# Two-layer pool/attention/FFN block in raw Bass: reordering of the last gate trip on ScalarE and VectorE, plus three VectorE waits on its own earlier work

A Trainium2 kernel in raw Bass, reviewed for correctness before it was run.

## The reference

~~~python
import jax, jax.numpy as jnp
from jax import lax
import numpy as np
D_MODEL = 1024
BATCH = 1
SEQ = 512
DEPTH = 2
CHUNK = 64
EPS = 1e-6
POOL_WINDOWS = (2, 4, 8, 16)
N_POOL_GROUPS = len(POOL_WINDOWS)
POOL_WIDTH = D_MODEL // 2
POOL_GROUP = POOL_WIDTH // N_POOL_GROUPS
HEAD_DIM = 64
N_Q_HEADS = 8
N_KV_HEADS = 2
GQ = N_Q_HEADS // N_KV_HEADS
Q_WIDTH = N_Q_HEADS * HEAD_DIM
KV_WIDTH = N_KV_HEADS * HEAD_DIM
WINDOW = 128
WINDOW_CHUNKS = WINDOW // CHUNK
ROPE_THETA = 10000.0
IN_WIDTH = POOL_WIDTH + Q_WIDTH + 2 * KV_WIDTH
N_BRANCHES = 2
D_FF = ((8 * D_MODEL // 3 + 255) // 256) * 256
kernel_name = "hybrid_pool_swa_sink_gated_block"
def rmsnorm(x, g):
    xf = x.astype(jnp.float32)
    y = xf * lax.rsqrt(jnp.mean(xf * xf, axis=-1, keepdims=True) + EPS)
    return (y * g.astype(jnp.float32)).astype(x.dtype)
def rope(t, pos):
    half = HEAD_DIM // 2
    freqs = ROPE_THETA ** (-jnp.arange(half, dtype=jnp.float32) / half)
    ang = pos.astype(jnp.float32)[:, None] * freqs[None, :]
    cos = jnp.cos(ang)[None, :, None, :]
    sin = jnp.sin(ang)[None, :, None, :]
    tf = t.astype(jnp.float32)
    t1, t2 = tf[..., :half], tf[..., half:]
    out = jnp.concatenate([t1 * cos - t2 * sin, t2 * cos + t1 * sin], axis=-1)
    return out.astype(t.dtype)
def multiscale_pool(u, w_group, scale):
    B, S, _ = u.shape
    uf = u.astype(jnp.float32).reshape(B, S, N_POOL_GROUPS, POOL_GROUP)
    c = jnp.pad(jnp.cumsum(uf, axis=1), ((0, 0), (1, 0), (0, 0), (0, 0)))
    t = jnp.arange(S)
    outs = []
    for g, w in enumerate(POOL_WINDOWS):
        start = jnp.maximum(t + 1 - w, 0)
        cg = c[:, :, g, :]
        total = cg[:, 1:] - jnp.take(cg, start, axis=1)
        cnt = (t + 1 - start).astype(jnp.float32)
        outs.append(total / cnt[None, :, None])
    pooled = jnp.stack(outs, axis=2) - uf
    y = jnp.einsum('bsgc,gcd->bsgd', pooled.astype(u.dtype), w_group)
    return y.reshape(B, S, POOL_WIDTH) * scale
def swa_sink_attention(q, k, v, sinks):
    B, S = q.shape[:2]
    n_chunks = S // CHUNK
    band_len = WINDOW_CHUNKS * CHUNK
    qc = q.reshape(B, n_chunks, CHUNK, N_KV_HEADS, GQ, HEAD_DIM)
    def band(t):
        tc = t.reshape(B, n_chunks, CHUNK, N_KV_HEADS, HEAD_DIM)
        tp = jnp.pad(tc, ((0, 0), (WINDOW_CHUNKS - 1, 0), (0, 0), (0, 0), (0, 0)))
        return jnp.concatenate([tp[:, i:i + n_chunks] for i in range(WINDOW_CHUNKS)], axis=2)
    kb, vb = band(k), band(v)
    s = jnp.einsum('bcqhgd,bckhd->bchgqk', qc, kb,
                   preferred_element_type=jnp.float32) * (HEAD_DIM ** -0.5)
    key_chunk = (jnp.arange(n_chunks)[:, None] - (WINDOW_CHUNKS - 1)
                 + jnp.arange(band_len)[None, :] // CHUNK)
    valid = (key_chunk >= 0)[None, :, None, None, None, :]
    s = jnp.where(valid, s, -jnp.inf)
    sink = sinks.astype(jnp.float32).reshape(N_KV_HEADS, GQ)[None, None, :, :, None, None]
    m = jnp.maximum(jnp.max(s, axis=-1, keepdims=True), sink)
    p = jnp.exp(s - m)
    p = p / (jnp.sum(p, axis=-1, keepdims=True) + jnp.exp(sink - m))
    o = jnp.einsum('bchgqk,bckhd->bcqhgd', p.astype(v.dtype), vb)
    return o.reshape(B, S, Q_WIDTH)
def setup_inputs(seed: int = 0) -> dict:
    key = jax.random.key(seed)
    ks = jax.random.split(key, 18)
    f32 = jnp.float32
    nrm = lambda k, shape, fan_in: jax.random.normal(k, shape, f32) * (fan_in ** -0.5)
    gain = lambda k, shape: 1.0 + 0.02 * jax.random.normal(k, shape, f32)
    return {
        "x": jax.random.normal(ks[0], (BATCH, SEQ, D_MODEL), f32),
        "norm_mix": gain(ks[1], (DEPTH, D_MODEL)),
        "w_in": nrm(ks[2], (DEPTH, D_MODEL, IN_WIDTH), D_MODEL),
        "pool_w": nrm(ks[3], (DEPTH, N_POOL_GROUPS, POOL_GROUP, POOL_GROUP), POOL_GROUP),
        "pool_scale": gain(ks[4], (DEPTH, POOL_WIDTH)),
        "w_branch_pool": nrm(ks[5], (DEPTH, POOL_WIDTH, D_MODEL), POOL_WIDTH),
        "w_branch_attn": nrm(ks[6], (DEPTH, Q_WIDTH, D_MODEL), Q_WIDTH),
        "sinks": 0.5 * jax.random.normal(ks[7], (DEPTH, N_Q_HEADS), f32),
        "w_gate": nrm(ks[8], (DEPTH, D_MODEL, N_BRANCHES * D_MODEL), D_MODEL),
        "b_gate": 0.01 * jax.random.normal(ks[9], (DEPTH, N_BRANCHES * D_MODEL), f32),
        "w_out": nrm(ks[10], (DEPTH, D_MODEL, D_MODEL), D_MODEL),
        "norm_ffn": gain(ks[11], (DEPTH, D_MODEL)),
        "w_ffn_gate": nrm(ks[12], (DEPTH, D_MODEL, D_FF), D_MODEL),
        "w_ffn_up": nrm(ks[13], (DEPTH, D_MODEL, D_FF), D_MODEL),
        "w_ffn_down": nrm(ks[14], (DEPTH, D_FF, D_MODEL), D_FF),
        "norm_final": gain(ks[15], (D_MODEL,)),
    }
def reference(x, norm_mix, w_in, pool_w, pool_scale, w_branch_pool, w_branch_attn, sinks,
              w_gate, b_gate, w_out, norm_ffn, w_ffn_gate, w_ffn_up, w_ffn_down, norm_final):
    B, S, _ = x.shape
    pos = jnp.arange(S)
    for l in range(DEPTH):
        h = rmsnorm(x, norm_mix[l])
        proj = h @ w_in[l]
        u = proj[..., :POOL_WIDTH]
        q = proj[..., POOL_WIDTH:POOL_WIDTH + Q_WIDTH].reshape(B, S, N_Q_HEADS, HEAD_DIM)
        k = proj[..., POOL_WIDTH + Q_WIDTH:POOL_WIDTH + Q_WIDTH + KV_WIDTH].reshape(
            B, S, N_KV_HEADS, HEAD_DIM)
        v = proj[..., POOL_WIDTH + Q_WIDTH + KV_WIDTH:].reshape(B, S, N_KV_HEADS, HEAD_DIM)
        a = multiscale_pool(u, pool_w[l], pool_scale[l]) @ w_branch_pool[l]
        q, k = rope(q, pos), rope(k, pos)
        b = swa_sink_attention(q, k, v, sinks[l]) @ w_branch_attn[l]
        gates = jax.nn.sigmoid(h @ w_gate[l] + b_gate[l])
        g_a, g_b = gates[..., :D_MODEL], gates[..., D_MODEL:]
        x = x + (g_a * a + g_b * b) @ w_out[l]
        h2 = rmsnorm(x, norm_ffn[l])
        x = x + (jax.nn.silu(h2 @ w_ffn_gate[l]) * (h2 @ w_ffn_up[l])) @ w_ffn_down[l]
    return rmsnorm(x, norm_final)
_drawn_inputs = setup_inputs
def setup_inputs(seed=0):
    import zlib
    import numpy as np
    out = dict(_drawn_inputs(seed))
    spreads = {}
    factors = {'norm_mix': 3.809,
     'pool_scale': 4.464,
     'sinks': 64.0,
     'b_gate': 8.0,
     'norm_ffn': 3.077,
     'norm_final': 8.195}
    for name, (base, spread) in spreads.items():
        noise = np.random.default_rng([zlib.crc32(name.encode()), seed]).standard_normal(out[name].shape)
        drawn = base * np.exp(spread * noise) if base else spread * noise
        out[name] = __import__('jax').numpy.asarray(drawn.astype(out[name].dtype))
    for name, factor in factors.items():
        out[name] = (out[name] * factor).astype(out[name].dtype)
    return out
~~~

## The kernel before

This version deadlocked:

~~~text
DeadlockException: Deadlock detected!
simulate(): machine quiescent with 8 timeline(s) still parked — deadlock:
  core 0 I-2151: parked on SemWait { wait: SyncWait { sync_type: semaphore, id: 112, ant_name: Some("lo_ready"), wait_mode: sem_ge_reg, wait_value: None, wait_reg: Some("PE_tmp_2147") }, receive_overhead_ns: 12 }
  core 0 I-3675: parked on SemWait { wait: SyncWait { sync_type: semaphore, id: 111, ant_name: Some("hi_ready"), wait_mode: sem_ge_reg, wait_value: None, wait_reg: Some("DVE_tmp_3672") }, receive_overhead_ns: 7 }
  core 0 I-3677: parked on DeviceAcquire { device: Engine { engine: DVE, component: WAIT_STAGE }, role: OTHER, parts: DeviceParts { mask: 65535, mode: 0 } }
  core 0 I-4154: parked on SemWait { wait: SyncWait { sync_type: semaphore, id: 112, ant_name: Some("lo_ready"), wait_mode: sem_ge_reg, wait_value: None, wait_reg: Some("SP_tmp_314") }, receive_overhead_ns: 0 }
  core 0 I-644: parked on SemWait { wait: SyncWait { sync_type: semaphore, id: 117, ant_name: Some("squared"), wait_mode: sem_ge_reg, wait_value: None, wait_reg: Some("Pool_tmp_641") }, receive_overhead_ns: 35 }
  core 0 I-646: parked on DeviceAcquire { device: Engine { engine: Pool, component: WAIT_STAGE }, role: OTHER, parts: DeviceParts { mask: 65535, mode: 0 } }
  core 0 I-946: parked on SemWait { wait: SyncWait { sync_type: semaphore, id: 144, ant_name: Some("probs_turned"), wait_mode: sem_ge_reg, wait_value: None, wait_reg: Some("Activation_tmp_938") }, receive_overhead_ns: 8 }
[cut]
~~~

Parts that the change does not touch are left out, as marked.

~~~python
from contextlib import ExitStack
import concourse.bass as bass
from concourse import mybir
P = 128
D_MODEL, SEQ, DEPTH = 1024, 512, 2
CHUNK, HEAD_DIM, EPS = 64, 64, 1e-6
N_GROUPS, PAD = 4, 16
D_FF = 2816
KT = D_MODEL // P
HT = D_FF // P
TT = SEQ // P
STRIP = 2 * P
N_CHUNKS = SEQ // CHUNK
POOL_WIDTH, Q_WIDTH = 512, 512
F32 = mybir.dt.float32
F32R = mybir.dt.float32r
ALU = mybir.AluOpType
ACT = mybir.ActivationFunctionType
AX = mybir.AxisListType
N_U, N_KV, N_Q, N_G, N_POOL, N_G7 = 0, 2, 3, 5, 12, 13
N_BRANCH, N_OUT, N_FFN, N_DOWN = 14, 18, 22, 44
STRIPS = N_DOWN + 12
T_U, T_KV, T_Q, T_G0, T_VW, T_G1, T_POOL, T_G7 = 0, 2, 3, 5, 6, 7, 13, 15
T_BRANCH, T_OUT, T_FFN, T_DOWN = 16, 24, 28, 50
TURNS = T_DOWN + 4
E_DOWN = 50
EVENTS = E_DOWN + 12
DOWN_PARTS = (8, 8, 6)
LAST_ROWS = (0, 1, 3, 2)
WARM = 4
# ... lines 31 to 44 left out
C_NEXT, C_FFN, C_BIAS, C_PSCALE, C_LAYER = 0, 8, 16, 32, 36
C_FIRST = DEPTH * C_LAYER
C_ALL = C_FIRST + KT
def trunk(nc, x, norm_mix, w_in, pool_w, pool_scale, w_branch_pool, w_branch_attn, sinks, w_gate,
          b_gate, w_out, norm_ffn, w_ffn_gate, w_ffn_up, w_ffn_down, norm_final, tables, out):
    ctx = ExitStack()
    with ctx:
# ... lines 52 to 117 left out
        psum = ctx.enter_context(nc.psum_tensor("psum", [P, 8, SEQ], F32))
        B_S, B_PT, B_O = 4, 6, 7
        def main(t):
            return psum[:, 2 * (t % 2):2 * (t % 2) + 2, :]
        def sem(name):
            return ctx.enter_context(nc.semaphore(name))
# ... lines 124 to 178 left out
        y_ready = sem("y_ready")
        def done(l, e):
            return l * EVENTS + (WARM + e + 1)
        def emptied(l, t):
# ... lines 183 to 188 left out
        def raw_free(l, n):
            return l * STRIPS + (n + 1)
        def split(l, n):
            return l * STRIPS + (n + 3)
        def landed(l, n):
# ... lines 194 to 196 left out
        def _(sp):
            def load(l, n, slot, first, second):
                sp.wait_ge(lo_ready, raw_free(l, n))
                for dst, src in (first, second):
                    sp.dma_start(raw[:, slot, dst[0]:dst[1], :], src).then_inc(raw_landed[slot], 16)
# ... lines 202 to 206 left out
            with sp.Fori(0, DEPTH) as l:
# ... lines 208 to 212 left out
                pw = pool_w.rearrange("l (k g) c d -> l c k g d", k=2)[bass.ds(l, 1)].rearrange(
                    "l c k g d -> (l c) k g d")
                sp.wait_ge(lo_ready, raw_free(l, N_POOL))
                for k in range(2):
                    sp.dma_start(raw[:, N_POOL % 2, k, :].rearrange("p (g d) -> p g d", g=2),
# ... lines 218 to 246 left out
        def _(pool):
# ... lines 248 to 259 left out
            POOL_STEPS = sum(g + 1 for g in range(N_GROUPS)) + 2 * N_GROUPS
            for i in range(4):
                sum_squares(i + 1, i == 0, i)
            with pool.Fori(0, DEPTH) as l:
# ... lines 264 to 266 left out
                for g in range(N_GROUPS):
# ... lines 268 to 270 left out
                    for e in range(g + 1):
# ... lines 272 to 275 left out
                        elif g:
                            pool.wait_ge(pooled, l * N_GROUPS + g)
                        nc.gpsimd.tensor_tensor(dst[:, 2 * d - 1:], src[:, 2 * d - 1:],
                                                src[:, d - 1:PAD + SEQ - d], ALU.add).then_inc(pool_step, 1)
# ... lines 280 to 283 left out
                    nc.gpsimd.tensor_tensor(mean[:, PAD:2 * PAD], src[:, PAD:2 * PAD], edge[:, g, :],
                                            ALU.mult).then_inc(pool_step, 1)
                    nc.gpsimd.tensor_scalar(mean[:, 2 * PAD:], src[:, 2 * PAD:], 1.0 / (2 << g), 1.0,
                                            ALU.mult, ALU.mult).then_inc(pool_step, 1)
                    step += 2
                    pool.wait_ge(pool_step, l * POOL_STEPS + step)
                    nc.gpsimd.tensor_tensor(u[:, PAD:], mean[:, PAD:], u[:, PAD:],
                                            ALU.subtract).then_inc(pooled, 1)
                assert step == POOL_STEPS
                for i in range(8):
                    sum_squares(l * 8 + (4 + i + 1), i % 4 == 0, l * 6 + (3 + i - i // 4))
        @block.scalar
        def _(act):
            act.dma_start(tab[:], tables).then_inc(consts_in, 16)
            r = 0
            for src in (norm_mix[1], norm_ffn[0], b_gate[0], pool_scale[0],
                        norm_final, norm_ffn[1], b_gate[1], pool_scale[1], norm_mix[0]):
                n = src.shape[0] // P
                act.dma_start(vec_rows[r:r + n, :], src.rearrange("(k p) -> k p", p=P)).then_inc(vec_in, 16)
                r += n
            for tt in range(TT):
                act.dma_start(rows[:, tt, :], x[0, tt * P:(tt + 1) * P, :]).then_inc(rows_in[tt], 16)
            with nc.allow_non_contiguous_dma(reason="a few scalars"):
                for l in range(DEPTH):
                    for h in range(2):
                        act.dma_start(sink_all[h * CHUNK:(h + 1) * CHUNK, l, :],
                                      sinks[l:l + 1, :].rearrange("a (j h) -> a h j", h=2)[:, h, :]
                                      .to_broadcast([CHUNK, 4])).then_inc(sink_in, 16)
            def hi_split(l, n, slot, k=KT, j=0):
                act.wait_ge(raw_landed[slot], landed(l, n) + 32 * j)
                act.wait_ge(products, slot_free(l, n) + 2 * j)
                nc.scalar.activation(w_hi[:, slot, 0:k, :], raw[:, slot, 0:k, :], ACT.Copy).then_inc(hi_ready, 1)
            def norm_pair(i, count, ready, gain):
                act.wait_ge(evacuated, ready)
                for m in (2 * i, 2 * i + 1):
                    nc.scalar.activation(n_hi[:, m, :], xT[:, m, :], ACT.Copy,
                                         scale=gain[:, m:m + 1]).then_inc(normed_hi, 1)
                if count is not None:
                    act.wait_ge(summed, count - 1)
                nc.scalar.activation(squares[:], xT[:, 2 * i:2 * i + 2, :], ACT.Square).then_inc(squared, 1)
            def norm_root(count):
                act.wait_ge(inverse, count)
                nc.scalar.activation(rcol[:], inv[:], ACT.Sqrt).then_inc(root, 1)
            def norm_row(count):
                act.wait_ge(spread, count)
                nc.scalar.activation(rstd[:], psum[:, 5, :], ACT.Copy).then_inc(rstd_ready, 1)
            act.wait_ge(vec_ready, 2)
            for i in range(4):
                norm_pair(i, i + 1 if i else None, i + 1, vec[:, C_FIRST:])
            def gate_tanh(l, g):
                act.wait_ge(evacuated, emptied(l, gate_turn(g)))
                for m in (2 * g, 2 * g + 1):
                    nc.scalar.activation(gate[:, m, :], gate[:, m, :], ACT.Tanh, scale=0.5,
                                         bias=cur[:, C_BIAS + m:C_BIAS + m + 1]).then_inc(tanh_done, 1)
            def exps(l, c):
                w = P if c else CHUNK
                act.wait_ge(shifted, l * N_CHUNKS + (c + 1))
                nc.scalar.activation(probs[:, :, 0:w], probs[:, :, 0:w], ACT.Exp).then_inc(exps_done, 1)
                nc.scalar.activation(esink[:], esink[:], ACT.Exp).then_inc(exps_done, 1)
            def move_probsT(l, c):
                act.wait_ge(probs_turned, l * N_CHUNKS + (c + 1))
                nc.scalar.activation(probsT[:], psum[:, B_PT, :].rearrange("p (j r) -> p j r", j=4),
                                     ACT.Copy).then_inc(probsT_ready, 1)
            def move_heads(l, c):
                act.wait_ge(heads_done, l * N_CHUNKS + (c + 1))
                nc.scalar.activation(a_hi[:, :, c * CHUNK:(c + 1) * CHUNK],
                                     psum[:, B_O, 0:4 * CHUNK].rearrange("p (j q) -> p j q", j=4),
                                     ACT.Copy).then_inc(heads_hi, 1)
            def mix_pair(l, i):
                act.wait_ge(mixed, l * 4 + (i + 1))
                nc.scalar.activation(m_hi[:, 2 * i:2 * i + 2, :], work[:], ACT.Copy).then_inc(mix_hi, 1)
            def ffn_gate(l, j):
                act.wait_ge(evacuated, emptied(l, T_FFN) + 2 * j)
                nc.scalar.activation(work[:], work[:], ACT.Silu).then_inc(silu_done, 1)
            def ffn_hidden(l, j, count):
                act.wait_ge(hidden, count)
                nc.scalar.activation(h_hi[:, bass.ds(j * 2, 2), :], squares[:], ACT.Copy).then_inc(hid_hi, 1)
            with act.Fori(0, DEPTH) as l:
                act.wait_ge(cur_ready, l * 2 + 2)
                hi_split(l, 0, 0)
                hi_split(l, 1, 1)
                norm_root(l * 2 + 1)
                hi_split(l, 2, 0)
                norm_row(l * 2 + 1)
                for n in range(3, 6):
                    hi_split(l, n, n % 2)
                for w in range(8):
                    if w:
                        move_probsT(l, w - 1)
                    if w < 7:
                        n = gate_strip(w) + 1
                        hi_split(l, n, n % 2, KT if n != N_POOL else 2)
                    else:
                        hi_split(l, N_G7, N_G7 % 2)
                    if w == 5:
                        act.wait_ge(pooled, l * N_GROUPS + N_GROUPS)
                        nc.scalar.activation(p_hi[:], u_pad[:, :, PAD:], ACT.Copy).then_inc(pooled_hi, 1)
                    if w:
                        gate_tanh(l, w - 1)
                    exps(l, w)
                    if w:
                        move_heads(l, w - 1)
                    if w == 7:
                        for g in range(N_GROUPS):
                            act.wait_ge(products, done(l, T_POOL + g // 2))
                            bank = 2 * ((T_POOL + g // 2) % 2) + g % 2
                            nc.scalar.activation(p_hi[:, g, :], psum[:, bank, :], ACT.Copy,
                                                 scale=cur[:, C_PSCALE + g:C_PSCALE + g + 1]).then_inc(y_hi, 1)
                        hi_split(l, N_BRANCH, 0)
                move_probsT(l, 7)
                hi_split(l, N_BRANCH + 1, 1)
                gate_tanh(l, 7)
                move_heads(l, 7)
                for i in range(4):
                    n = N_BRANCH + 2 + i
                    if i < 3:
                        hi_split(l, n, n % 2)
                        mix_pair(l, i)
                    else:
                        mix_pair(l, i)
                        hi_split(l, n, n % 2)
                for i in range(4):
                    norm_pair(i, l * 8 + (4 + i + 1), emptied(l, T_OUT + i), cur[:, C_FFN:])
                    n = N_OUT + 2 + i
                    hi_split(l, n, n % 2)
                norm_root(l * 2 + 2)
                hi_split(l, N_FFN + 2, 0)
                norm_row(l * 2 + 2)
                ffn_gate(l, 0)
                with act.Fori(1, HT // 2) as j:
                    ffn_hidden(l, j - 1, l * (HT // 2) + j)
                    hi_split(l, N_FFN + 1, 1, j=j)
                    ffn_gate(l, j)
                    hi_split(l, N_FFN + 2, 0, j=j)
                ffn_hidden(l, HT // 2 - 1, l * (HT // 2) + HT // 2)
                for n in range(N_DOWN + 1, STRIPS):
                    i, r = divmod(n - 1 - N_DOWN, 3)
                    if r == 0 and i:
                        norm_pair(i - 1, l * 8 + (8 + i), emptied(l, T_DOWN + i - 1), cur[:, C_NEXT:])
                    hi_split(l, n, n % 2, DOWN_PARTS[(n - N_DOWN) % 3])
                norm_pair(3, l * 8 + 12, emptied(l, T_DOWN + 3), cur[:, C_NEXT:])
            norm_root(2 * DEPTH + 1)
        @block.tensor
        def _(pe):
            def three(bank, slot, k, m, hi, lo, start, stop):
                c = slice(m * P, (m + 1) * P)
                nc.tensor.matmul(bank, w_lo[:, slot, k, c], hi, start=start, stop=False)
                nc.tensor.matmul(bank, w_hi[:, slot, k, c], lo, start=False, stop=False)
                return nc.tensor.matmul(bank, w_hi[:, slot, k, c], hi, start=False, stop=stop)
            def strip(slot, t, hi, lo, k0=0, k1=KT, r0=0, before=None, first=True, last=True):
                for k in range(k0, k1):
                    if before and k in before:
                        before[k]()
                    for m in range(2):
                        mm = three(main(t)[:, m, :], slot, k, m, hi[:, r0 + k - k0, :], lo[:, r0 + k - k0, :],
                                   first and k == k0, last and k == k1 - 1)
                mm.then_inc(products, 1)
            def ready(l, n, t=None):
                pe.wait_ge(lo_ready, split(l, n))
                if t is not None:
                    pe.wait_ge(evacuated, bank_free(l, t))
            def column_sums(sums):
                pe.wait_ge(summed, sums)
                for tt in range(TT):
                    mm = nc.tensor.matmul(psum[:, 4, tt:tt + 1], sumsq[:, tt * P:(tt + 1) * P],
                                          ones[:, 0:1], start=True, stop=True)
                mm.then_inc(col_sums, 1)
            def spread_rstd(count):
                pe.wait_ge(diagonal, count)
# ... lines 453 to 459 left out
            def scores(l, c):
                k0 = max(c - 1, 0) * CHUNK
                w = (c + 1) * CHUNK - k0
                for j in range(4):
                    for h in range(2):
                        part = slice(h * CHUNK, (h + 1) * CHUNK)
                        keys = k_own if j // 2 == h else k_swap
                        mm = nc.tensor.matmul(psum[part, B_S + c % 2, j * P:j * P + w],
                                              qT[part, j, c * CHUNK:(c + 1) * CHUNK],
                                              keys[part, k0:k0 + w], start=True, stop=True)
                mm.then_inc(scores_done, 1)
            def turn_probs(l, c):
                pe.wait_ge(probs_ready, l * N_CHUNKS + (c + 1))
                for j in range(4):
                    mm = nc.tensor.transpose(psum[:, B_PT, j * P:(j + 1) * P], probs[:, j, :], ident)
                mm.then_inc(probs_turned, 1)
            def heads_wait(l, c):
                pe.wait_ge(probsT_ready, l * N_CHUNKS + (c + 1))
# ... lines 478 to 481 left out
            def heads(l, c):
                keys = slice(0, P if c else CHUNK)
                win = max(c - 1, 0)
                for g in range(2):
                    for h in range(2):
                        o = psum[h * HEAD_DIM:(h + 1) * HEAD_DIM, B_O, g * P:(g + 1) * P]
                        mm = nc.tensor.matmul(o.rearrange("p (j q) -> p j q", j=2),
                                              v_win[keys, win, g * HEAD_DIM:(g + 1) * HEAD_DIM],
                                              probsT[keys, 2 * g:2 * g + 2, h * CHUNK:(h + 1) * CHUNK],
                                              start=True, stop=True)
                mm.then_inc(heads_done, 1)
            pe.wait_ge(consts_in, 16)
            pe.wait_ge(vec_in, 16 * 9)
            nc.tensor.transpose(psum[:, 0, 0:C_ALL], vec_rows[:], ident[0:C_ALL, 0:C_ALL]).then_inc(vec_turned, 1)
            pe.wait_ge(vec_ready, 2)
            pe.wait_ge(ones_ready, 2)
            for m in range(KT):
# ... lines 499 to 503 left out
                if m % 2:
                    mm.then_inc(products, 1)
            with pe.Fori(0, DEPTH) as l:
                def normed(base):
                    return {2 * i: (lambda i=i: pe.wait_ge(normed_lo, l * 8 + (base + i + 1)))
                            for i in range(4)}
                ready(l, 0, T_U)
# ... lines 511 to 517 left out
                for w in range(8):
                    before = {}
                    if w:
# ... lines 521 to 523 left out
                        before[4] = lambda c=w: scores(l, c)
                    before[7 if w == 0 else 3] = lambda c=w: scores_wait(l, c)
                    if w == 7:
                        pe.wait_ge(lo_ready, split(l, N_POOL))
                        pe.wait_ge(pooled_lo, l + 1)
                        for g in range(N_GROUPS):
# ... lines 530 to 534 left out
                            if g % 2:
                                mm.then_inc(products, 1)
                    n, t = gate_strip(w), gate_turn(w)
                    ready(l, n, t)
                    strip(n % 2, t, n_hi, n_lo, before=before)
                    if w == 0:
                        scores(l, 0)
                        pe.wait_ge(evacuated, bank_free(l, T_VW))
                        for i in range(N_CHUNKS - 1):
                            mm = nc.tensor.transpose(main(T_VW)[:, i // 4, (i % 4) * P:(i % 4 + 1) * P],
                                                     vT[:, i * CHUNK:i * CHUNK + P], ident)
                        mm.then_inc(products, 1)
                for i in range(4):
                    n, t = N_BRANCH + i, T_BRANCH + 2 * i
                    ready(l, n, t)
                    before = {1: lambda: turn_probs(l, 7), 2: lambda: heads_wait(l, 7), 3: lambda: heads(l, 7)} if i == 0 else None
                    strip(n % 2, t, p_hi, p_lo, 0, 4, before=before)
                    pe.wait_ge(evacuated, bank_free(l, t + 1))
# ... lines 553 to 555 left out
                with pe.Fori(0, 2) as i:
                    for s in range(2):
                        pe.wait_ge(lo_ready, split(l, N_OUT + s) + 2 * i)
                        pe.wait_ge(evacuated, bank_free(l, T_OUT + s) + 2 * i)
                        before = {2 * q: (lambda q=q: pe.wait_ge(mix_lo, l * 4 + (q + 1))) for q in range(4)}
                        strip(s, s, m_hi, m_lo, before=before)
                def ffn(j, stats=None):
                    for s in range(2):
                        pe.wait_ge(lo_ready, split(l, N_FFN + s) + 2 * j)
                        pe.wait_ge(evacuated, bank_free(l, T_FFN + s) + 2 * j)
                        before = None
# ... lines 567 to 574 left out
                with pe.Fori(0, 2) as i:
                    for s in range(6):
                        r = s % 3
                        pe.wait_ge(lo_ready, split(l, N_DOWN + s) + 6 * i)
                        if r == 0:
                            pe.wait_ge(evacuated, bank_free(l, T_DOWN + s // 3) + 2 * i)
# ... lines 581 to 588 left out
            END = DEPTH * TURNS + WARM
# ... lines 590 to 593 left out
            for i, tt in enumerate(LAST_ROWS):
# ... lines 595 to 597 left out
                for m in range(KT):
                    mm = turn_x(tt, m)
                mm.then_inc(y_turned, 1)
        @block.vector
        def _(dve):
# ... lines 603 to 605 left out
            def lo_split(l, n, slot, k=KT, j=0):
                dve.wait_ge(hi_ready, l * STRIPS + (n + 1) + 2 * j)
                nc.vector.tensor_tensor(w_lo[:, slot, 0:k, :], raw[:, slot, 0:k, :],
                                        w_hi[:, slot, 0:k, :].bitcast(F32), ALU.subtract).then_inc(lo_ready, 1)
            def norm_pair(i, count, gain):
                for m in (2 * i, 2 * i + 1):
                    dve.wait_ge(normed_hi, count * 2 - (2 * i + 1 - m))
                    mm = nc.vector.scalar_tensor_tensor(n_lo[:, m, :], xT[:, m, :], gain[:, m:m + 1],
                                                        n_hi[:, m, :].bitcast(F32), ALU.mult, ALU.subtract)
                mm.then_inc(normed_lo, 1)
            def norm_columns(count):
                dve.wait_ge(col_sums, count)
# ... lines 618 to 621 left out
            def norm_diagonal(count):
                dve.wait_ge(root, count)
                nc.vector.tensor_tensor(diag[:], ident.unsqueeze(1).to_broadcast([P, TT, P]),
                                        rcol[:].unsqueeze(2).to_broadcast([P, TT, P]),
                                        ALU.mult).then_inc(diagonal, 1)
            def pair(ap):
                return ap.unsqueeze(1).to_broadcast([P, 2, SEQ])
            dve.wait_ge(vec_turned, 1)
            nc.vector.tensor_copy(vec[:], psum[:, 0, 0:C_ALL]).then_inc(vec_ready, 1)
            dve.wait_ge(vec_ready, 1)
            bias = vec[:, 0:C_FIRST].rearrange("p (l c) -> p l c", l=DEPTH)[:, :, C_BIAS:C_PSCALE]
            nc.vector.tensor_scalar(bias, bias, 0.5, None, ALU.mult).then_inc(vec_ready, 1)
            for i in range(4):
                dve.wait_ge(products, i + 1)
                nc.vector.tensor_copy(xT[:, 2 * i:2 * i + 2, :], psum[:, 2 * i:2 * i + 2, :]).then_inc(evacuated, 1)
                dve.wait_ge(evacuated, i + 1)
                norm_pair(i, i + 1, vec[:, C_FIRST:])
            dve.wait_ge(sink_in, 16 * 2 * DEPTH)
            dve.wait_ge(vec_ready, 2)
            def rotate(l, t, n_rot, dsts, count):
# ... lines 642 to 646 left out
                for q in range(4):
                    a, b = q * 32, (q ^ 1) * 32
                    mm = nc.vector.tensor_tensor(
                        squares[a:a + 32, 0:n_rot, :], src[b:b + 32],
                        sin_r[b:b + 32, :].unsqueeze(1).to_broadcast([32, n_rot, SEQ]), ALU.mult)
                mm.then_inc(rope_terms, 1)
                dve.wait_ge(rope_terms, count)
                for dst, part in dsts:
                    mm = nc.vector.tensor_tensor(dst, work[part, 0:n_rot, :], squares[part, 0:n_rot, :], ALU.add)
                return mm
            STEPS = 5
            def shift_scores(l, c):
# ... lines 659 to 663 left out
                dve.wait_ge(softmax_step, at + 1)
                nc.vector.scalar_tensor_tensor(peak[:], top_s[:], HEAD_DIM ** -0.5, sink[:], ALU.mult,
                                               ALU.max).then_inc(softmax_step, 1)
                dve.wait_ge(softmax_step, at + 2)
                nc.vector.tensor_tensor(esink[:], sink[:], peak[:], ALU.subtract)
                if c:
                    dve.wait_ge(probs_turned, l * N_CHUNKS + c)
                nc.vector.scalar_tensor_tensor(probs[:, :, 0:w], s, HEAD_DIM ** -0.5,
                                               peak[:].unsqueeze(2).to_broadcast([P, 4, w]), ALU.mult,
                                               ALU.subtract).then_inc(shifted, 1)
            def normalise(l, c):
                w = P if c else CHUNK
                at = l * (STEPS * N_CHUNKS) + STEPS * c
                dve.wait_ge(exps_done, l * (2 * N_CHUNKS) + 2 * (c + 1))
                nc.vector.tensor_reduce(total[:], probs[:, :, 0:w], AX.X, ALU.add).then_inc(softmax_step, 1)
                dve.wait_ge(softmax_step, at + 3)
                nc.vector.tensor_tensor(total_all[:], total[:], esink[:], ALU.add).then_inc(softmax_step, 1)
                dve.wait_ge(softmax_step, at + 4)
                nc.vector.reciprocal(inv_total[:], total_all[:]).then_inc(softmax_step, 1)
                dve.wait_ge(softmax_step, at + 5)
                nc.vector.tensor_tensor(probs[:, :, 0:w], probs[:, :, 0:w],
                                        inv_total[:].unsqueeze(2).to_broadcast([P, 4, w]),
                                        ALU.mult).then_inc(probs_ready, 1)
            def move_heads(l, c):
                dve.wait_ge(heads_hi, l * N_CHUNKS + (c + 1))
                cols = slice(c * CHUNK, (c + 1) * CHUNK)
                nc.vector.tensor_tensor(a_lo[:, :, cols],
                                        psum[:, B_O, 0:4 * CHUNK].rearrange("p (j q) -> p j q", j=4),
                                        a_hi[:, :, cols].bitcast(F32), ALU.subtract).then_inc(heads_lo, 1)
            def scaled(l, t, dst, event=None):
                dve.wait_ge(products, done(l, t if event is None else event))
                nc.vector.tensor_tensor(dst, main(t), pair(rstd[:]), ALU.mult).then_inc(evacuated, 1)
            def mix_pair(l, i):
                t = T_BRANCH + 2 * i
                if i == 0:
                    dve.wait_ge(tanh_done, l * 16 + 16)
                else:
                    dve.wait_ge(mix_hi, l * 4 + i)
                dve.wait_ge(products, done(l, t))
                nc.vector.scalar_tensor_tensor(work[:], gate[:, 2 * i:2 * i + 2, :], 1.0, main(t), ALU.add,
                                               ALU.mult).then_inc(evacuated, 1)
                dve.wait_ge(products, done(l, t + 1))
                nc.vector.scalar_tensor_tensor(squares[:], gate[:, KT + 2 * i:KT + 2 * i + 2, :], 1.0,
                                               main(t + 1), ALU.add, ALU.mult).then_inc(evacuated, 1)
                dve.wait_ge(evacuated, emptied(l, t + 1))
                nc.vector.tensor_tensor(work[:], work[:], squares[:], ALU.add).then_inc(mixed, 1)
                dve.wait_ge(mix_hi, l * 4 + (i + 1))
                dve.wait_ge(mixed, l * 4 + (i + 1))
                nc.vector.tensor_tensor(m_lo[:, 2 * i:2 * i + 2, :], work[:],
                                        m_hi[:, 2 * i:2 * i + 2, :].bitcast(F32), ALU.subtract).then_inc(mix_lo, 1)
            def residual(l, i, t, event, factor, count, gain):
                dve.wait_ge(products, done(l, event))
                tiles = xT[:, 2 * i:2 * i + 2, :]
                nc.vector.scalar_tensor_tensor(tiles, main(t), factor, tiles, ALU.mult,
                                               ALU.add).then_inc(evacuated, 1)
                dve.wait_ge(evacuated, emptied(l, t))
                norm_pair(i, count, gain)
            def ffn_gate(l, j):
                dve.wait_ge(products, done(l, T_FFN) + 2 * j)
                nc.vector.tensor_tensor(work[:], main(T_FFN), pair(rstd[:]), ALU.mult).then_inc(evacuated, 1)
            def ffn_hidden(l, j, count):
                dve.wait_ge(products, done(l, T_FFN + 1) + 2 * j)
                nc.vector.tensor_tensor(squares[:], main(T_FFN + 1), pair(rstd[:]), ALU.mult).then_inc(evacuated, 1)
                dve.wait_ge(evacuated, emptied(l, T_FFN + 1) + 2 * j)
                dve.wait_ge(silu_done, count)
                nc.vector.tensor_tensor(squares[:], squares[:], work[:], ALU.mult).then_inc(hidden, 1)
                dve.wait_ge(hidden, count)
                dve.wait_ge(hid_hi, count)
                tiles = bass.ds(j * 2, 2)
                nc.vector.tensor_tensor(h_lo[:, tiles, :], squares[:], h_hi[:, tiles, :].bitcast(F32),
                                        ALU.subtract).then_inc(hid_lo, 1)
            with dve.Fori(0, DEPTH) as l:
                nc.vector.tensor_copy(cur[:], vec[:, bass.ds(l * C_LAYER, C_LAYER)]).then_inc(cur_ready, 1)
                nc.vector.tensor_copy(sink[:], sink_all[:, bass.ds(l, 1), :].rearrange("p a j -> p (a j)")
                                      ).then_inc(cur_ready, 1)
                nc.vector.memset(u_pad[:, :, 0:PAD], 0.0).then_inc(pads_clear, 1)
                dve.wait_ge(cur_ready, l * 2 + 2)
                lo_split(l, 0, 0)
                lo_split(l, 1, 1)
                norm_columns(l * 2 + 1)
                norm_diagonal(l * 2 + 1)
                lo_split(l, 2, 0)
                dve.wait_ge(rstd_ready, l * 2 + 1)
                scaled(l, T_U, u_pad[:, 0:2, PAD:])
                nc.vector.tensor_tensor(cos_r[:], cos, rstd[:], ALU.mult)
                nc.vector.tensor_tensor(sin_r[:], sin, rstd[:], ALU.mult).then_inc(tables_scaled, 1)
                lo_split(l, 3, 1)
                scaled(l, T_U + 1, u_pad[:, 2:4, PAD:])
                lo_split(l, 4, 0)
                dve.wait_ge(tables_scaled, l + 1)
                dve.wait_ge(products, done(l, T_KV))
                nc.vector.tensor_tensor(vT[:], main(T_KV)[:, 1, :], rstd[:], ALU.mult)
                lower, upper = slice(0, HEAD_DIM), slice(HEAD_DIM, P)
                rotate(l, T_KV, 1, [(k_own[:].unsqueeze(1), slice(0, P)),
                                    (k_swap[upper, :].unsqueeze(1), lower),
                                    (k_swap[lower, :].unsqueeze(1), upper)],
                       l * 3 + 1).then_inc(evacuated, 1)
                lo_split(l, 5, 1)
                dve.wait_ge(products, done(l, T_Q))
                rotate(l, T_Q, 2, [(qT[:, 0:2, :], slice(0, P))], l * 3 + 2).then_inc(evacuated, 1)
                for w in range(8):
                    def split_next():
                        if w < 7:
                            n = gate_strip(w) + 1
                            lo_split(l, n, n % 2, KT if n != N_POOL else 2)
                        else:
                            lo_split(l, N_G7, N_G7 % 2)
                    if w == 0:
                        split_next()
                        dve.wait_ge(products, done(l, T_Q + 1))
                        rotate(l, T_Q + 1, 2, [(qT[:, 2:4, :], slice(0, P))], l * 3 + 3).then_inc(evacuated, 1)
                    else:
                        g = w - 1
                        scaled(l, gate_turn(g), gate[:, 2 * g:2 * g + 2, :])
                        if w == 1:
                            dve.wait_ge(products, done(l, T_VW))
                            flat = main(T_VW).rearrange("p a b -> p (a b)")[:, 0:(N_CHUNKS - 1) * P]
                            nc.vector.tensor_copy(v_win[:].rearrange("p a b -> p (a b)"), flat).then_inc(evacuated, 1)
                        split_next()
                    if w == 5:
                        dve.wait_ge(pooled_hi, l + 1)
                        nc.vector.tensor_tensor(p_lo[:], u_pad[:, :, PAD:], p_hi[:].bitcast(F32),
                                                ALU.subtract).then_inc(pooled_lo, 1)
                    shift_scores(l, w)
                    normalise(l, w)
                    if w:
                        move_heads(l, w - 1)
                    if w == 7:
                        for g in range(N_GROUPS):
                            t = T_POOL + g // 2
                            dve.wait_ge(y_hi, l * N_GROUPS + (g + 1))
                            mm = nc.vector.scalar_tensor_tensor(p_lo[:, g, :], main(t)[:, g % 2, :],
                                                                cur[:, C_PSCALE + g:C_PSCALE + g + 1],
                                                                p_hi[:, g, :].bitcast(F32), ALU.mult, ALU.subtract)
                            if g % 2:
                                mm.then_inc(evacuated, 1)
                        lo_split(l, N_BRANCH, 0)
                scaled(l, T_G7, gate[:, 14:16, :])
                lo_split(l, N_BRANCH + 1, 1)
                move_heads(l, 7)
                for i in range(4):
                    n = N_BRANCH + 2 + i
                    if i < 3:
                        lo_split(l, n, n % 2)
                        mix_pair(l, i)
                    else:
                        mix_pair(l, i)
                        lo_split(l, n, n % 2)
                for i in range(4):
                    residual(l, i, T_OUT + i, T_OUT + i, 0.5, l * 8 + (4 + i + 1), cur[:, C_FFN:])
                    n = N_OUT + 2 + i
                    lo_split(l, n, n % 2)
                norm_columns(l * 2 + 2)
                norm_diagonal(l * 2 + 2)
                lo_split(l, N_FFN + 2, 0)
                dve.wait_ge(rstd_ready, l * 2 + 2)
                ffn_gate(l, 0)
                with dve.Fori(1, HT // 2) as j:
                    ffn_hidden(l, j - 1, l * (HT // 2) + j)
                    lo_split(l, N_FFN + 1, 1, j=j)
                    ffn_gate(l, j)
                    lo_split(l, N_FFN + 2, 0, j=j)
                ffn_hidden(l, HT // 2 - 1, l * (HT // 2) + HT // 2)
                for n in range(N_DOWN + 1, STRIPS):
                    i, r = divmod(n - 1 - N_DOWN, 3)
                    if r == 0 and i:
                        residual(l, i - 1, T_DOWN + i - 1, E_DOWN + 3 * i - 1, 1.0, l * 8 + (8 + i),
                                 cur[:, C_NEXT:])
                    lo_split(l, n, n % 2, DOWN_PARTS[(n - N_DOWN) % 3])
                residual(l, 3, T_DOWN + 3, E_DOWN + 11, 1.0, l * 8 + 12, cur[:, C_NEXT:])
            norm_columns(2 * DEPTH + 1)
            dve.wait_ge(root, 2 * DEPTH + 1)
            dve.wait_ge(gain_in, 16)
            for i, tt in enumerate(LAST_ROWS):
                dve.wait_ge(y_turned, i + 1)
                nc.vector.scalar_tensor_tensor(rows[:, tt, :], psum[:, 2 * tt:2 * tt + 2, :].rearrange("p a b -> p (a b)"),
                                               rcol[:, tt:tt + 1], final_gain, ALU.mult,
                                               ALU.mult).then_inc(y_ready, 1)
def rotary_tables():
    import numpy as np
# ... lines 844 to 851 left out
_INS = ["x", "norm_mix", "w_in", "pool_w", "pool_scale", "w_branch_pool", "w_branch_attn", "sinks",
        "w_gate", "b_gate", "w_out", "norm_ffn", "w_ffn_gate", "w_ffn_up", "w_ffn_down", "norm_final"]
def kernel(**inputs):
# ... lines 855 to 860 left out
    for name in _INS:
        a = _np.ascontiguousarray(inputs[name])
        arrays[f"in_{name}_dram"] = a
        args.append(nc.dram_tensor(f"in_{name}_dram", a.shape, _mybir.dt.from_np(a.dtype), kind="ExternalInput").ap())
    t = rotary_tables()
    arrays["tables_dram"] = t
    args.append(nc.dram_tensor("tables_dram", t.shape, _mybir.dt.from_np(t.dtype), kind="ExternalInput").ap())
    args.append(nc.dram_tensor("out_dram", (1, SEQ, D_MODEL), _mybir.dt.float32, kind="ExternalOutput").ap())
# ... lines 869 to 872 left out
~~~

## The change

The kernel streams 56 weight strips per layer through two slots, splits each into an F32R high part and a remainder, and interleaves the attention chunks with the gate strips. The previous version stopped in gate trip 7. There ScalarE waited for attention results that TensorE could only produce after the strip split and the pool evacuation that ScalarE and VectorE still owed. The change puts the split of `N_G7` and the pool-branch scaling (`p_hi`, `p_lo`) ahead of the attention steps of that trip. It also makes VectorE wait for its own earlier reads before it overwrites `work`, `squares` and `cur`.

~~~diff
--- before.py
+++ after.py
@@ -367,15 +367,20 @@
                 norm_row(l * 2 + 1)
                 for n in range(3, 6):
                     hi_split(l, n, n % 2)
                 for w in range(8):
+                    if w == 7:
+                        hi_split(l, N_G7, N_G7 % 2)
+                        for g in range(N_GROUPS):
+                            act.wait_ge(products, done(l, T_POOL + g // 2))
+                            bank = 2 * ((T_POOL + g // 2) % 2) + g % 2
+                            nc.scalar.activation(p_hi[:, g, :], psum[:, bank, :], ACT.Copy,
+                                                 scale=cur[:, C_PSCALE + g:C_PSCALE + g + 1]).then_inc(y_hi, 1)
                     if w:
                         move_probsT(l, w - 1)
                     if w < 7:
                         n = gate_strip(w) + 1
                         hi_split(l, n, n % 2, KT if n != N_POOL else 2)
-                    else:
-                        hi_split(l, N_G7, N_G7 % 2)
                     if w == 5:
                         act.wait_ge(pooled, l * N_GROUPS + N_GROUPS)
                         nc.scalar.activation(p_hi[:], u_pad[:, :, PAD:], ACT.Copy).then_inc(pooled_hi, 1)
                     if w:
@@ -383,13 +388,8 @@
                     exps(l, w)
                     if w:
                         move_heads(l, w - 1)
                     if w == 7:
-                        for g in range(N_GROUPS):
-                            act.wait_ge(products, done(l, T_POOL + g // 2))
-                            bank = 2 * ((T_POOL + g // 2) % 2) + g % 2
-                            nc.scalar.activation(p_hi[:, g, :], psum[:, bank, :], ACT.Copy,
-                                                 scale=cur[:, C_PSCALE + g:C_PSCALE + g + 1]).then_inc(y_hi, 1)
                         hi_split(l, N_BRANCH, 0)
                 move_probsT(l, 7)
                 hi_split(l, N_BRANCH + 1, 1)
                 gate_tanh(l, 7)
@@ -697,9 +697,9 @@
                 t = T_BRANCH + 2 * i
                 if i == 0:
                     dve.wait_ge(tanh_done, l * 16 + 16)
                 else:
-                    dve.wait_ge(mix_hi, l * 4 + i)
+                    dve.wait_ge(mix_lo, l * 4 + i)
                 dve.wait_ge(products, done(l, t))
                 nc.vector.scalar_tensor_tensor(work[:], gate[:, 2 * i:2 * i + 2, :], 1.0, main(t), ALU.add,
                                                ALU.mult).then_inc(evacuated, 1)
                 dve.wait_ge(products, done(l, t + 1))
@@ -721,8 +721,9 @@
             def ffn_gate(l, j):
                 dve.wait_ge(products, done(l, T_FFN) + 2 * j)
                 nc.vector.tensor_tensor(work[:], main(T_FFN), pair(rstd[:]), ALU.mult).then_inc(evacuated, 1)
             def ffn_hidden(l, j, count):
+                dve.wait_ge(lo_ready, split(l, N_FFN + 2) + 2 * j)
                 dve.wait_ge(products, done(l, T_FFN + 1) + 2 * j)
                 nc.vector.tensor_tensor(squares[:], main(T_FFN + 1), pair(rstd[:]), ALU.mult).then_inc(evacuated, 1)
                 dve.wait_ge(evacuated, emptied(l, T_FFN + 1) + 2 * j)
                 dve.wait_ge(silu_done, count)
@@ -732,8 +733,9 @@
                 tiles = bass.ds(j * 2, 2)
                 nc.vector.tensor_tensor(h_lo[:, tiles, :], squares[:], h_hi[:, tiles, :].bitcast(F32),
                                         ALU.subtract).then_inc(hid_lo, 1)
             with dve.Fori(0, DEPTH) as l:
+                dve.wait_ge(normed_lo, l * 8 + 4)
                 nc.vector.tensor_copy(cur[:], vec[:, bass.ds(l * C_LAYER, C_LAYER)]).then_inc(cur_ready, 1)
                 nc.vector.tensor_copy(sink[:], sink_all[:, bass.ds(l, 1), :].rearrange("p a j -> p (a j)")
                                       ).then_inc(cur_ready, 1)
                 nc.vector.memset(u_pad[:, :, 0:PAD], 0.0).then_inc(pads_clear, 1)
@@ -779,8 +781,17 @@
                             dve.wait_ge(products, done(l, T_VW))
                             flat = main(T_VW).rearrange("p a b -> p (a b)")[:, 0:(N_CHUNKS - 1) * P]
                             nc.vector.tensor_copy(v_win[:].rearrange("p a b -> p (a b)"), flat).then_inc(evacuated, 1)
                         split_next()
+                    if w == 7:
+                        for g in range(N_GROUPS):
+                            t = T_POOL + g // 2
+                            dve.wait_ge(y_hi, l * N_GROUPS + (g + 1))
+                            mm = nc.vector.scalar_tensor_tensor(p_lo[:, g, :], main(t)[:, g % 2, :],
+                                                                cur[:, C_PSCALE + g:C_PSCALE + g + 1],
+                                                                p_hi[:, g, :].bitcast(F32), ALU.mult, ALU.subtract)
+                            if g % 2:
+                                mm.then_inc(evacuated, 1)
                     if w == 5:
                         dve.wait_ge(pooled_hi, l + 1)
                         nc.vector.tensor_tensor(p_lo[:], u_pad[:, :, PAD:], p_hi[:].bitcast(F32),
                                                 ALU.subtract).then_inc(pooled_lo, 1)
@@ -788,16 +799,8 @@
                     normalise(l, w)
                     if w:
                         move_heads(l, w - 1)
                     if w == 7:
-                        for g in range(N_GROUPS):
-                            t = T_POOL + g // 2
-                            dve.wait_ge(y_hi, l * N_GROUPS + (g + 1))
-                            mm = nc.vector.scalar_tensor_tensor(p_lo[:, g, :], main(t)[:, g % 2, :],
-                                                                cur[:, C_PSCALE + g:C_PSCALE + g + 1],
-                                                                p_hi[:, g, :].bitcast(F32), ALU.mult, ALU.subtract)
-                            if g % 2:
-                                mm.then_inc(evacuated, 1)
                         lo_split(l, N_BRANCH, 0)
                 scaled(l, T_G7, gate[:, 14:16, :])
                 lo_split(l, N_BRANCH + 1, 1)
                 move_heads(l, 7)
~~~

## The check

The check is the build for the chip, then a run in the instruction-level simulator with its race detector on. The run must end, and the outputs must be finite and agree with the reference within bounds. The ways it can end:

A. it passes
B. a data race: two accesses to the same memory (SBUF, PSUM or DRAM) that nothing orders, a PSUM bank conflict among them
C. a semaphore race: a wait that different increments can meet, or an increment or clear that is not ordered with a wait and can change what the wait sees
D. deadlock or hang: instructions wait on each other for ever, whether the build finds the cycle, the simulator stops, or the run times out
E. NaN or inf turns up in an output or on the way
F. wrong values: finite, but they differ from the reference by more than the check allows
G. a read of memory that was never written or still holds another tile's data, or an access out of bounds
H. the build refuses the kernel: no space, an operand or instruction that the hardware rules do not allow, or a check of the builder such as low-precision accumulation
I. the chip stops the program with an error

## The review, before the run

**The old cycle, trip w = 7.** ScalarE sat in `move_probsT(l, 6)`. The matching `turn_probs` runs inside TensorE's strip 13, which needs `ready(l, 13, 15)`. That needs the lo split of strip 13, whose hi split came after `move_probsT`. It also needs turn 13 evacuated, which VectorE did only after `shift_scores(l, 7)`, and those scores are issued inside the same strip. Both edges had to move.

**New order, traced.**
- ScalarE `hi_split(l, N_G7, 1)` needs strip 11 consumed (event 12). TensorE's strip for w = 6 depends on no trip 7 work.
- VectorE evacuates turn 12, then `split_next()` splits strip 13.
- TensorE's pool matmuls need `split(l, N_POOL)` (trip 6), `pooled_lo` (trip 5) and turns 11 and 12 emptied. All are available.
- ScalarE writes the four `p_hi` groups after `done(l, 13)` and `done(l, 14)`. VectorE follows on `y_hi` and empties turns 13 and 14.
- Strip 13 can then start. `move_probsT(6)`, scores 7, `exps(7)` and heads 6 follow without a back edge.
- `hi_split(l, N_BRANCH, 0)` still precedes `move_probsT(l, 7)`, whose transposes sit in strip 14. Safe.

**Counts.**
- Hi and lo splits per layer: strips 0–13 (14), 14–15 (2), 16–23 (8), 24 (1), the j loop (20), 45–55 (11). That is 56 = `STRIPS`; no split is duplicated or lost by the move.
- `evacuated` still rises in turn order 12, 13, 14, 15. `y_hi` rises by 4 per layer.

**PSUM.** Turn 13 uses banks 2–3 and turn 14 banks 0–1. VectorE reads group g only after `y_hi` reaches g+1, while ScalarE is on the next bank. TensorE reuses banks 2–3 only after turn 13 is emptied. The PSUM page's rule, that different engines may not overlap in one bank and quadrant, holds.

**p_hi / p_lo.** The pooled values are overwritten only after the `products` increment of the matmuls that read them. Strip 14 reads the new values after `bank_free(l, 16)`, so after turn 14's evacuation, which follows all four `y_hi`.

**The three new waits.**
- `mix_lo, l * 4 + i`: pair i−1 has already issued its `m_lo`, so the wait can be met, and `work` is then free.
- `split(l, N_FFN + 2) + 2 * j`: before the hidden step of index j, strips through 24+2j are issued. For j = 10 that is strip 44, also issued. That split follows the previous `h_lo`, so `squares` is free.
- `normed_lo, l * 8 + 4`: four initial pairs plus eight per layer, so 4 and 12. Both are reached before the trip, and `cur` is free.

**Code the earlier run never reached.**
- Branch: strip 16 waits for event 17, and turn 18 waits for turn 16 emptied by `mix_pair(0)`. No cycle.
- Output: residual i waits for strip 18+i. Strips 18 and 19 are split beforehand, and strip 20+i after residual i.
- FFN: gate strip 22+2j was split in the previous trip. `silu_done`, `hidden` and `hid_hi`, with the added `lo_ready` wait, close the reuse of `work` and `squares`.
- Down: residual events 52, 55, 58 and 61 match the 8, 8, 6 parts. Turn 52 waits for turn 50.
- Layer 1: `raw_free(1, 0)` = 57 is met by strip 54's split, given the offset of 2 in `lo_ready`. The earlier run got far enough to confirm that offset.

**Numerics.** The softmax is shifted by the larger of row maximum and sink. The gate is 0.5·(1 + tanh), with the 0.5 in the output residual and the bias halved beforehand. The three-product split keeps nearly fp32 accuracy. The change moves no arithmetic.

**Least trust.** The unseen lines deserve it: the statistics placement inside `ffn(j, stats)`, `slot_free` and `landed` across layers, and the final gain load and last transposes. The earlier run stopped before the FFN and the tail.

Chances: A 63%, B 11%, C 3%, D 11%, E 2%, F 6%, G 2%, H 1%, I 1%.

Forecast: A.

## The result

The version passed the check.

## Why

**The cycle that stopped the earlier version.** In its trip `w == 7`, code order was as follows.
- ScalarE ran `move_probsT(l, w - 1)`, and only then `hi_split(l, N_G7, N_G7 % 2)`.
- VectorE ran `scaled` for turn 12, then `lo_split(l, N_G7, N_G7 % 2)`, then `shift_scores(l, w)`.
- TensorE ran the pool matmuls, `ready(l, n, t)` with n = 13 and t = 15, and then the strip that carries the attention steps.

ScalarE waited on `probs_turned` for transposes behind TensorE's `ready`. TensorE waited on `lo_ready` for VectorE's split of strip 13. VectorE waited on `hi_ready` for ScalarE's split, which stood behind ScalarE's wait. The log shows these three semaphores on these three engines. Trips 1 to 6 have no such cycle, because `n = gate_strip(w) + 1` splits trip w+1's strip one trip early. In trip 6 that rule reaches `N_POOL` (12), so strip 13 is first split in trip 7.

**A second cycle behind it.** The old pool evacuation stood after `shift_scores` and `normalise` on VectorE, and after `move_heads(l, w - 1)` on ScalarE. TensorE's turn 15 reuses the banks of turn 13, so it needed that evacuation before the strip that issues scores 7. Moving only the split would have met this edge next (not run). The change moves both on ScalarE and the evacuation on VectorE, whose split of strip 13 already stood before `shift_scores`.

**Why the new order is safe.**
- ScalarE's moved loop waits only for `done(l, T_POOL + g // 2)`, and VectorE's follows it on `y_hi`. That `done` rests on `split(l, N_POOL)` from trip 6, `pooled_lo` from trip 5, and turn 12, which VectorE empties before `split_next()`.
- `p_hi` is overwritten only after the `products` increment of the matmuls that read it. `p_lo` follows through `dve.wait_ge(y_hi, l * N_GROUPS + (g + 1))`.
- That wait also keeps the two engines off one bank: ScalarE is finished with a group's bank before VectorE reads it. TensorE's return to banks 2–3 follows the increment under `if g % 2:`.
- Evacuation order stays 12, 13, 14, 15, and split order stays 12, 13, 14, so the counted waits keep their meaning.

**The three added waits.** Each asks VectorE for its own past work, and each sits one step from waiting on its own future.
- `mix_lo, l * 4 + i` covers pairs 0 to i−1. One more would name the increment at the end of the same call.
- `split(l, N_FFN + 2) + 2 * j` names strip 24+2j, issued before hidden step j. Strip 25+2j is issued after that step, so naming it would hang.
- `normed_lo, l * 8 + 4` asks for 4 and 12. The fifth increment comes inside the first trip, so asking for 5 there would hang.

In program order the waits follow the last `m_lo` read of `work`, the last `h_lo` read of `squares`, and the last norm read of `cur`. ScalarE's reads of `cur` are covered as well, since VectorE's `norm_pair` waits on `normed_hi`.

**What the evidence does not settle.** The earlier version stopped before it could show whether those three waits were needed, and no run without them that gets past that point is shown. The bodies of `bank_free`, `emptied`, `slot_free` and `scores_wait` are left out above. That they agree with the counts rests on the pass.

## On a chip

The Trainium skill's page "ScalarE: Activation LUTs" says activations are table approximations and gives `Sqrt` a loose error budget, so the `norm_root` result and the final error should be measured on a chip. Nothing shown tells how closely the simulator follows those tables, and no chip run is shown.

## The review in hindsight

The forecast was right. The deciding step was to treat trip 7 as two back edges, the strip split and the pool evacuation: "Both edges had to move." It then followed the new order on three engines until no engine waited for something behind itself. The split count to 56 and the bounds on the three self-waits spoke against hangs from a lost split or from the new waits, and the pass agrees with them.

One statement went further than its evidence: "The earlier run got far enough to confirm that offset." The deadlock log names semaphores and wait registers but prints no values (`wait_value: None`). The stopping point is inferred from code order, and the layer 1 count rests on `raw_free` and `split` as printed. The conclusion about 57 is still correct: `split(0, 54)` is 57.

The review's reading that the three waits clear `work`, `squares` and `cur` agrees with program order. Whether the kernel fails without them is not shown by any run.

## What to carry to other kernels

When a deadlock is repaired by moving code on in-order engines, list every edge into the stuck region, not only those in the log. Here a second edge stood behind the first: the split was moved on ScalarE, and the pool evacuation on both engines. Look first at the trip where a regular look-ahead is interrupted, as `N_POOL` interrupts the strip numbering. For each wait an engine makes on its own semaphore, count that the increment it names was issued earlier in the same stream, in the first and last trip.
